# Software-pipelined weight preparation for the chunk-0 Strassen-style gate/up units, with a later start and new pacing

A Trainium2 kernel in Tile, reviewed for correctness before it was run.

## The reference

~~~python
import jax, jax.numpy as jnp
from jax import lax
import numpy as np
D_MODEL = 1024
BATCH = 1
SEQ = 1024
DEPTH = 1
DEC_BATCH = 1
DEC_SEQ = 32
PAST_LEN = 256
CHUNK = 64
HEAD_DIM = 64
H_MLSTM = 4
H_FOX = 8
G_GMLP = 4
D_MLSTM = H_MLSTM * HEAD_DIM
D_FOX = H_FOX * HEAD_DIM
D_GMLP = G_GMLP * HEAD_DIM
D_MIX = D_MLSTM + D_FOX + D_GMLP
MLP_CHUNK = 128
Q_BLOCK = 128
D_FF = ((8 * D_MODEL + 3 * 256 - 1) // (3 * 256)) * 256
IN_SIZES = (D_MLSTM, D_MLSTM, D_MLSTM, D_MLSTM, H_MLSTM, H_MLSTM, D_FOX, D_FOX, D_FOX, H_FOX, D_GMLP, D_GMLP)
N_IN = 4 * D_MLSTM + 2 * H_MLSTM + 3 * D_FOX + H_FOX + 2 * D_GMLP
ALPHA = (2 * DEPTH) ** 0.25
BETA = (8 * DEPTH) ** -0.25
LN_EPS = 1e-5
HN_EPS = 1e-6
FOX_SCALE = HEAD_DIM ** -0.5
kernel_name = "hybrid_mlstm_fox_gmlp_stream_step"
def _layer_norm(x, g, b):
    xf = x.astype(jnp.float32)
    mu = xf.mean(-1, keepdims=True)
    var = jnp.square(xf - mu).mean(-1, keepdims=True)
    return ((xf - mu) * lax.rsqrt(var + LN_EPS) * g + b).astype(x.dtype)
def _head_norm(h):
    mu = h.mean(-1, keepdims=True)
    var = jnp.square(h - mu).mean(-1, keepdims=True)
    return (h - mu) * lax.rsqrt(var + HN_EPS)
def _mlstm_chunk(carry, inp):
    C0, n0, m0 = carry
    q, k, v, li, lf = inp
    L = q.shape[1]
    bT = jnp.cumsum(lf, axis=1).transpose(0, 2, 1)
    liT = li.transpose(0, 2, 1)
    causal = jnp.tril(jnp.ones((L, L), bool))
    dmat = jnp.where(causal, bT[..., :, None] - bT[..., None, :] + liT[..., None, :], -jnp.inf)
    inter = m0[..., None] + bT
    m = jnp.maximum(inter, dmat.max(-1))
    w_intra = jnp.exp(dmat - m[..., None])
    w_inter = jnp.exp(inter - m)
    s = jnp.einsum('bthd,bshd->bhts', q, k) * w_intra
    num = (jnp.einsum('bhts,bshd->bthd', s, v)
           + jnp.einsum('bthk,bhkv->bthv', q, C0) * w_inter.transpose(0, 2, 1)[..., None])
    den = s.sum(-1) + jnp.einsum('bthk,bhk->bht', q, n0) * w_inter
    den = jnp.maximum(jnp.abs(den), jnp.exp(-m))
    h = num / den.transpose(0, 2, 1)[..., None]
    m_end = m[..., -1]
    w_end = jnp.exp(dmat[..., -1, :] - m_end[..., None])
    d0 = jnp.exp(inter[..., -1] - m_end)
    C1 = d0[..., None, None] * C0 + jnp.einsum('bhs,bshk,bshv->bhkv', w_end, k, v)
    n1 = d0[..., None] * n0 + jnp.einsum('bhs,bshk->bhk', w_end, k)
    return (C1, n1, m_end), h
def _mlstm(q, k, v, li, lf, state0, blk):
    B, S = q.shape[:2]
    nc = S // blk
    def to_blocks(a):
        return a.reshape(B, nc, blk, *a.shape[2:]).swapaxes(0, 1)
    final, h = lax.scan(_mlstm_chunk, state0,
                        (to_blocks(q), to_blocks(k), to_blocks(v), to_blocks(li), to_blocks(lf)))
    return h.swapaxes(0, 1).reshape(B, S, H_MLSTM, HEAD_DIM), final
def _fox_prompt(q, k, v, logf):
    B, S = q.shape[:2]
    nb = S // Q_BLOCK
    Ft = jnp.cumsum(logf, axis=1).transpose(0, 2, 1)
    qb = q.reshape(B, nb, Q_BLOCK, H_FOX, HEAD_DIM).swapaxes(0, 1)
    Fb = Ft.reshape(B, H_FOX, nb, Q_BLOCK).transpose(2, 0, 1, 3)
    pos_k = jnp.arange(S)
    def block(args):
        i, qi, Fi = args
        pos_q = i * Q_BLOCK + jnp.arange(Q_BLOCK)
        logits = (jnp.einsum('bthd,bshd->bhts', qi, k) * FOX_SCALE
                  + Fi[..., None] - Ft[:, :, None, :])
        logits = jnp.where(pos_k[None, :] <= pos_q[:, None], logits, -jnp.inf)
        p = jax.nn.softmax(logits, axis=-1)
        return jnp.einsum('bhts,bshd->bthd', p, v)
    out = lax.map(block, (jnp.arange(nb), qb, Fb))
    return out.swapaxes(0, 1).reshape(B, S, H_FOX, HEAD_DIM)
def _fox_sample(q, k, v, logf, k_c, v_c, logf_c):
    P, T = k_c.shape[1], q.shape[1]
    k_all = jnp.concatenate([k_c, k], axis=1)
    v_all = jnp.concatenate([v_c, v], axis=1)
    Ft = jnp.cumsum(jnp.concatenate([logf_c, logf], axis=1), axis=1).transpose(0, 2, 1)
    logits = (jnp.einsum('bthd,bshd->bhts', q, k_all) * FOX_SCALE
              + Ft[:, :, P:, None] - Ft[:, :, None, :])
    mask = jnp.arange(P + T)[None, :] <= (P + jnp.arange(T))[:, None]
    p = jax.nn.softmax(jnp.where(mask, logits, -jnp.inf), axis=-1)
    return jnp.einsum('bhts,bshd->bthd', p, v_all)
def _spatial_gate(u, vn, ws, bs):
    B, S, _ = u.shape
    L = min(S, MLP_CHUNK)
    w = jnp.where(jnp.tril(jnp.ones((L, L), bool)), ws[:, :L, :L], 0.0)
    vc = vn.reshape(B, S // L, L, G_GMLP, HEAD_DIM)
    z = jnp.einsum('gts,bnsgc->bntgc', w, vc) + bs[:, :L].T[None, None, :, :, None]
    return u * z.reshape(B, S, D_GMLP).astype(u.dtype)
def _layer(x, c, p, cache):
    (w_ada, b_ada, w_in, b_mlstm_i, b_mlstm_f, mlstm_norm_g, b_fox_f, gmlp_ln_g, gmlp_ln_b,
     gmlp_ws, gmlp_bs, w_o, ln1_g, ln1_b, w_gate, w_up, w_down, ln2_g, ln2_b) = p
    B, S, _ = x.shape
    dt = x.dtype
    f32 = jnp.float32
    mod = jax.nn.silu(c) @ w_ada + b_ada
    sh1, sc1, g1, sh2, sc2, g2 = jnp.split(mod[:, None, :], 6, axis=-1)
    h = x * (1 + sc1) + sh1
    split_at = np.cumsum(IN_SIZES)[:-1].tolist()
    mq, mk, mv, mo, mi, mf, fq, fk, fv, ff, gu, gv = jnp.split(h @ w_in, split_at, axis=-1)
    def heads(a, n):
        return a.reshape(B, S, n, HEAD_DIM).astype(f32)
    li = mi.astype(f32) + b_mlstm_i
    lf = jax.nn.log_sigmoid(mf.astype(f32) + b_mlstm_f)
    if cache is None:
        st0 = (jnp.zeros((B, H_MLSTM, HEAD_DIM, HEAD_DIM), f32),
               jnp.zeros((B, H_MLSTM, HEAD_DIM), f32),
               jnp.full((B, H_MLSTM), -jnp.inf, f32))
        blk = CHUNK
    else:
        st0 = (cache[3].astype(f32), cache[4].astype(f32), cache[5].astype(f32))
        blk = S
    hm, (C1, n1, m1) = _mlstm(heads(mq, H_MLSTM), heads(mk, H_MLSTM) * HEAD_DIM ** -0.5,
                              heads(mv, H_MLSTM), li, lf, st0, blk)
    hm = (_head_norm(hm) * mlstm_norm_g.reshape(H_MLSTM, HEAD_DIM)
          * jax.nn.sigmoid(heads(mo, H_MLSTM)))
    fk_h, fv_h = heads(fk, H_FOX), heads(fv, H_FOX)
    logf = jax.nn.log_sigmoid(ff.astype(f32) + b_fox_f)
    if cache is None:
        hf = _fox_prompt(heads(fq, H_FOX), fk_h, fv_h, logf)
    else:
        hf = _fox_sample(heads(fq, H_FOX), fk_h, fv_h, logf,
                         cache[0].astype(f32), cache[1].astype(f32), cache[2].astype(f32))
    vn = _layer_norm(gv, gmlp_ln_g, gmlp_ln_b)
    hg = _spatial_gate(gu, vn, gmlp_ws, gmlp_bs)
    mix = jnp.concatenate([hm.reshape(B, S, D_MLSTM).astype(dt),
                           hf.reshape(B, S, D_FOX).astype(dt), hg], axis=-1) @ w_o
    x = _layer_norm(ALPHA * x + (1 + g1) * mix, ln1_g, ln1_b)
    h = x * (1 + sc2) + sh2
    y = (jax.nn.silu(h @ w_gate) * (h @ w_up)) @ w_down
    x = _layer_norm(ALPHA * x + (1 + g2) * y, ln2_g, ln2_b)
    new = (fk_h.astype(dt), fv_h.astype(dt), logf.astype(dt),
           C1.astype(dt), n1.astype(dt), m1.astype(dt), vn)
    return x, new
def setup_inputs(seed: int = 0) -> dict:
    key = jax.random.key(seed)
    ks = jax.random.split(key, 40)
    cnt = [0]
    def nk():
        cnt[0] += 1
        return ks[cnt[0] - 1]
    def nrm(shape, s=1.0):
        return s * jax.random.normal(nk(), shape, jnp.float32)
    def uni(shape, lo, hi):
        return jax.random.uniform(nk(), shape, jnp.float32, lo, hi)
    return {
        'x_prompt': nrm((BATCH, SEQ, D_MODEL)),
        'x_sample': nrm((DEC_BATCH, DEC_SEQ, D_MODEL)),
        'cache_fox_k': nrm((DEPTH, DEC_BATCH, PAST_LEN, H_FOX, HEAD_DIM)),
        'cache_fox_v': nrm((DEPTH, DEC_BATCH, PAST_LEN, H_FOX, HEAD_DIM)),
        'cache_fox_logf': jax.nn.log_sigmoid(3.5 + nrm((DEPTH, DEC_BATCH, PAST_LEN, H_FOX))),
        'state_mlstm_C': nrm((DEPTH, DEC_BATCH, H_MLSTM, HEAD_DIM, HEAD_DIM), 0.5),
        'state_mlstm_n': nrm((DEPTH, DEC_BATCH, H_MLSTM, HEAD_DIM), 0.5),
        'state_mlstm_m': nrm((DEPTH, DEC_BATCH, H_MLSTM)),
        'c_prompt': nrm((BATCH, D_MODEL)),
        'c_sample': nrm((DEC_BATCH, D_MODEL)),
        'w_ada': nrm((DEPTH, D_MODEL, 6 * D_MODEL), 0.5 * D_MODEL ** -0.5),
        'b_ada': nrm((DEPTH, 6 * D_MODEL), 0.05),
        'w_in': nrm((DEPTH, D_MODEL, N_IN), D_MODEL ** -0.5),
        'b_mlstm_i': nrm((DEPTH, H_MLSTM), 0.1),
        'b_mlstm_f': uni((DEPTH, H_MLSTM), 3.0, 6.0),
        'mlstm_norm_g': 1.0 + nrm((DEPTH, D_MLSTM), 0.05),
        'b_fox_f': uni((DEPTH, H_FOX), 2.0, 5.0),
        'gmlp_ln_g': 1.0 + nrm((DEPTH, D_GMLP), 0.05),
        'gmlp_ln_b': nrm((DEPTH, D_GMLP), 0.05),
        'gmlp_ws': nrm((DEPTH, G_GMLP, MLP_CHUNK, MLP_CHUNK), MLP_CHUNK ** -0.5),
        'gmlp_bs': 1.0 + nrm((DEPTH, G_GMLP, MLP_CHUNK), 0.1),
        'w_o': nrm((DEPTH, D_MIX, D_MODEL), BETA * D_MIX ** -0.5),
        'ln1_g': 1.0 + nrm((DEPTH, D_MODEL), 0.05),
        'ln1_b': nrm((DEPTH, D_MODEL), 0.05),
        'w_gate': nrm((DEPTH, D_MODEL, D_FF), D_MODEL ** -0.5),
        'w_up': nrm((DEPTH, D_MODEL, D_FF), D_MODEL ** -0.5),
        'w_down': nrm((DEPTH, D_FF, D_MODEL), BETA * D_FF ** -0.5),
        'ln2_g': 1.0 + nrm((DEPTH, D_MODEL), 0.05),
        'ln2_b': nrm((DEPTH, D_MODEL), 0.05),
    }
def reference(x_prompt, x_sample, cache_fox_k, cache_fox_v, cache_fox_logf, state_mlstm_C, state_mlstm_n,
              state_mlstm_m, c_prompt, c_sample, w_ada, b_ada, w_in, b_mlstm_i, b_mlstm_f, mlstm_norm_g,
              b_fox_f, gmlp_ln_g, gmlp_ln_b, gmlp_ws, gmlp_bs, w_o, ln1_g, ln1_b, w_gate, w_up, w_down,
              ln2_g, ln2_b):
    xp, xs = x_prompt, x_sample
    new_p, new_s = [], []
    for l in range(DEPTH):
        p = (w_ada[l], b_ada[l], w_in[l], b_mlstm_i[l], b_mlstm_f[l], mlstm_norm_g[l], b_fox_f[l],
             gmlp_ln_g[l], gmlp_ln_b[l], gmlp_ws[l], gmlp_bs[l], w_o[l], ln1_g[l], ln1_b[l],
             w_gate[l], w_up[l], w_down[l], ln2_g[l], ln2_b[l])
        xp, st_p = _layer(xp, c_prompt, p, None)
        xs, st_s = _layer(xs, c_sample, p, (cache_fox_k[l], cache_fox_v[l], cache_fox_logf[l],
                                             state_mlstm_C[l], state_mlstm_n[l], state_mlstm_m[l]))
        new_p.append(st_p)
        new_s.append(st_s)
    def stk(lst, i):
        return jnp.stack([e[i] for e in lst], axis=0)
    return (xp, xs,
            stk(new_p, 0), stk(new_p, 1), stk(new_p, 2), stk(new_p, 3), stk(new_p, 4), stk(new_p, 5),
            stk(new_s, 0), stk(new_s, 1), stk(new_s, 2), stk(new_s, 3), stk(new_s, 4), stk(new_s, 5),
            stk(new_s, 6))
_drawn_inputs = setup_inputs
def setup_inputs(seed=0):
    import zlib
    import numpy as np
    out = dict(_drawn_inputs(seed))
    spreads = {}
    factors = {'cache_fox_logf': 31.829, 'mlstm_norm_g': 8.0, 'gmlp_bs': 3.118}
    for name, (base, spread) in spreads.items():
        noise = np.random.default_rng([zlib.crc32(name.encode()), seed]).standard_normal(out[name].shape)
        drawn = base * np.exp(spread * noise) if base else spread * noise
        out[name] = __import__('jax').numpy.asarray(drawn.astype(out[name].dtype))
    for name, factor in factors.items():
        out[name] = (out[name] * factor).astype(out[name].dtype)
    return out
~~~

## The kernel before

This version passed the check below.

Parts that the change does not touch are left out, as marked.

~~~python
from contextlib import ExitStack
import concourse.bass as bass
import concourse.tile as tile
from concourse import mybir
from concourse.masks import make_causal_mask, make_identity, make_upper_triangular
F32 = mybir.dt.float32
F32R = mybir.dt.float32r
AF = mybir.ActivationFunctionType
ALU = mybir.AluOpType
AX = mybir.AxisListType
PSUM = bass.MemoryType.PSUM
DRAM = bass.MemoryType.DRAM
P = 128
D = 1024
KT = 8
S = 1024
T = 1056
NS = 32
PAST = 256
GO = (0, 512)
GN = (512, 544)
QD = 2
MM = (((0, 256), (256, 512)), ((0, 272), (272, 544)))
LN = MM
WIDE = ((0, 512),)
GROUPS = ((0, 3), (3, 3), (6, 4), (10, 4), (14, 4), (18, 4))
WOB = 5
UPF = 0
LWE = 1
NB = (3, 2, 2)
PRE = 5
EB = 4
T1 = (0, 0, 0, 2)
XB, AB = (3, 6)
HPA = 200
MLB = (1, 2, 3, 4, 5)
RESE = "pp"
TAFF = ("aaaaaaaa", "aaaaaaav")
ORDER = "q0 f0 g q1 a f1 a g S q2 f2 k1p s a q3 f3 a v q4 f4 a q5 f5 o a m0 G0 q6 f6 a m1 G1p G2p q7 m2 f7 a m3 G3"
FP = (0, 1)
RAW = 3
WAKE = (10, 11)
WB = 3
FF = 22
SJ = 3
S0 = 3
PACE = 1.9
TS = 1
ALPHA = 2.0 ** 0.25
LN_EPS = 1e-5
HN_EPS = 1e-6
NEG = -1e30
def weave(*parts):
    parts = list(parts)
    while parts:
        for p in list(parts):
            if next(p, parts) is parts:
                parts.remove(p)
def f(ap):
    return ap.bitcast(F32)
class Kernel:
    def __init__(self, ctx, tc, d):
        self.ctx, self.tc, self.nc, self.d = ctx, tc, tc.nc, d
        self.n = 0
        self.phase = "start"
    def pool(self, name, bufs=1, ctx=None, **kw):
        if "space" not in kw:
            kw["reuse_waits"] = "tile"
        return (ctx or self.ctx).enter_context(self.tc.tile_pool(name=name, bufs=bufs, **kw))
    def t(self, pool, shape, dt=F32, tag=None, bufs=None):
        self.n += 1
        kw = {} if bufs is None else {"bufs": bufs}
        return pool.tile(shape, dt, tag=tag, name=f"{self.phase}_{tag}_{self.n}", **kw)
    def load(self, out, in_):
        self.lastload = self.nc.sync.dma_start(out, in_)
        return self.lastload
    def store(self, out, in_, eng=None):
        return (eng or self.nc.sync).dma_start(out, in_)
    def traced(self, part):
        n = len(self.nc.cur_bb.bb.instructions)
        next(part)
        return self.nc.cur_bb.bb.instructions[n:]
    def tie(self, ins, target, engines):
        for i in ins:
            if i.engine in engines and "DMA" not in type(i).__name__ and "Dma" not in type(i).__name__:
                self.tc.add_manual_dep(i, target.ins.name, mybir.DependencyInfo(
                    mybir.DependencyClass.NoSync, mybir.DependencyReason.SCHED_ONLY), reason="order")
    def weights(self, src, nk, ncol, eng=None, pool=None):
        nc = self.nc
        pool, width = (pool, 1024) if pool else (self.wp, 1056)
        out = []
        step = min(nk, 1056 // ncol)
        for k0 in range(0, nk, step):
            w = step * ncol
            raw = self.t(self.wp, [P, 1056], F32, "raw", RAW)
            self.load(raw[:, :w], src[:, k0 * ncol:k0 * ncol + w])
            hi = self.t(pool, [P, width], F32R, "whi", WB)
            lo = self.t(pool, [P, width], F32R, "wlo", WB)
            nc.scalar.copy(hi[:, :w], raw[:, :w])
            (eng or nc.vector).tensor_tensor(lo[:, :w], raw[:, :w], f(hi[:, :w]), ALU.subtract)
            self.raws = (self.raws if k0 else []) + [raw[:, k * ncol:(k + 1) * ncol] for k in range(step)]
            for k in range(step):
# ... lines 103 to 112 left out
    def constants(self):
# ... lines 114 to 116 left out
        self.colp = t([P, 92], "colp")
        self.ct = self.t(self.wp, [P, KT, 2], F32, "whi", WB)
        self.load(self.ct, d["cT"])
        self.ones32 = t([P, 32], "ones32")
# ... lines 121 to 145 left out
        self.cs = t([P, KT, 2], "cs")
        e = self.t(self.wp, [P, KT, 2], F32, "wlo", WB)
        nc.scalar.activation(e, self.ct, AF.Exp, scale=-1.0)
        nc.vector.tensor_scalar(e, e, 1.0, None, ALU.add)
# ... lines 150 to 155 left out
    def ada(self, units, pool, tag, bufs, ppool, ptag):
        self.phase = "ada"
        for _ in self.ada_parts(units, [self.ada_load(u, pool, tag, bufs) for u in units], ppool, ptag):
            pass
    def ada_load(self, u, pool, tag, bufs):
        raws = []
# ... lines 162 to 188 left out
    def ada_end(self, u, po):
        for half in range(2):
            self.nc.vector.tensor_scalar(self.mod[:, u, half, :], po[:, half, :],
                                         self.colp[:, 2 * u + half:2 * u + half + 1],
                                         1.0 if half == 1 or u >= 16 else 0.0, ALU.add, ALU.add)
        if u >= 16:
            self.nc.vector.tensor_scalar(self.mod[:, u], self.mod[:, u], 1.0 / ALPHA, None, ALU.mult)
# ... lines 196 to 233 left out
    def pinned(self, first, *engines):
        for e in engines:
            chain = [i for i in self.nc.cur_bb.bb.instructions[first:] if i.engine == e]
            for a, b in zip(chain, chain[1:]):
                self.tc.add_manual_dep(b, a.name, mybir.DependencyInfo(
                    mybir.DependencyClass.NoSync, mybir.DependencyReason.SCHED_ONLY), reason="pinned")
    def fm_first(self, src):
        nc = self.nc
        N = 384
# ... lines 243 to 260 left out
        def unit(k):
            ada[k] = self.ada_parts((k,), (araw[k],), self.pt, "t")
            next(ada[k])
        def split(k):
            hi, lo = (self.t(self.wp, [P, 1056], F32R, x, WB)[:, :2 * N] for x in ("whi", "wlo"))
            nc.scalar.copy(hi, raw[k])
# ... lines 267 to 408 left out
    def evac_gv(self, tt, ps, n):
# ... lines 410 to 421 left out
        if tt == 8:
            self.store(self.d["o_vn"], v[:n])
    def evac_qk(self, h, act=False):
        nc = self.nc
        def evac(o, n, ps):
# ... lines 427 to 489 left out
    def gates(self):
# ... lines 491 to 502 left out
        R = 36
# ... lines 504 to 583 left out
        A = scan[1][:, 64:]
        E = small(R, 2)
# ... lines 586 to 589 left out
        EI = small(R, 2, 9)
# ... lines 591 to 632 left out
    def mlstm(self, j):
        self.phase = "mlstm"
        nc, mx = self.nc, self.mx
        L = P if j < 8 else NS
        C = self.C if j < 8 else self.Cs
# ... lines 638 to 877 left out
    def sample_decay(self):
# ... lines 879 to 889 left out
        F, M = (t([72, N], x, 1)[64:72] for x in ("mw", "mb"))
# ... lines 891 to 896 left out
    def fox_sample(self):
# ... lines 898 to 900 left out
        N = PAST + NS
# ... lines 902 to 1006 left out
    KORDER = ((2, 3, 4, 6, 7, 5, 0, 1), (6, 7, 0, 1, 2, 3, 4, 5))
    def operand(self, c, pool):
        if c == 0:
            if 0 not in self.hh:
# ... lines 1011 to 1092 left out
    def ln1(self, c, st, a, b):
        self.phase = f"lna{c}"
        nc, z, hh, hl, sl = self.nc, self.z[c], self.hh[c][a], self.hl[c][a], slice(a, b)
        r, e = self.ln_stats(st, sl)
        if c == 0:
            yield from self.ln1_pairs(z, hh, hl, sl, r, e)
            return
        for k in range(KT):
# ... lines 1101 to 1109 left out
            if c:
                self.store(self.dh[c][:, k, sl], h)
            nc.scalar.copy(hh[:, k, :b - a], h)
            nc.vector.tensor_tensor(hl[:, k, :b - a], h, f(hh[:, k, :b - a]), ALU.subtract)
    def ln1_pairs(self, z, hh, hl, sl, r, e):
        nc, n = self.nc, sl.stop - sl.start
        two = lambda x: x.unsqueeze(1).to_broadcast([P, 2, n])
        last = None
        for k in range(0, KT, 2):
# ... lines 1119 to 1121 left out
            with self.tc.issue_after(last.ins) if last else ExitStack():
                nc.vector.tensor_tensor(zk, zk, two(r), ALU.mult)
            last = nc.vector.tensor_tensor(zk, zk, two(e), ALU.add)
            h = self.t(self.p2, [P, 544], F32, "sil", 2)[:, :2 * n].rearrange("p (k n) -> p k n", k=2)
            for i in range(2):
                nc.scalar.activation(h[:, i], zk[:, i], AF.Identity, bias=self.lnb[:, k + i, 0:1],
                                     scale=self.lng[:, k + i, 0:1])
            self.store(self.dh[0][:, k:k + 2, sl], h)
            nc.scalar.copy(hh[:, k:k + 2, :n], h)
            nc.vector.tensor_tensor(hl[:, k:k + 2, :n], h, f(hh[:, k:k + 2, :n]), ALU.subtract)
    def ln1_res(self, c):
        self.phase = f"lna{c}"
# ... lines 1134 to 1150 left out
    def up_weights(self, j):
        return [self.weights(self.d["w_gu"][j][:, i * 1024:(i + 1) * 1024], KT, P) for i in range(2)]
    def up(self, c, j, act, pool, cuts, w=None):
        self.phase = f"up{c}"
        nc, hh, hl = self.nc, self.hh[c], self.hl[c]
        ah, al = act[j] = [self.t(pool, [P, GN[c]], F32R, x, 5) for x in ("acth", "actl")]
        w = w or self.up_weights(j)
        for a, b in cuts:
            ps = []
            for i in range(2):
                p = self.t((self.pg, self.pu)[i], [P, 512], F32, self.utag[i])[:, :b - a]
                self.gemm(p, w[i], slice(0, P), lambda k: hh[a][:, k, :b - a], lambda k: hl[a][:, k, :b - a])
                ps.append(p)
                if i == 0:
# ... lines 1165 to 1173 left out
            nc.vector.tensor_tensor(s, ps[1], s, ALU.mult)
            nc.scalar.copy(ah[:, a:b], s)
            self.lastact = nc.vector.tensor_tensor(al[:, a:b], s, f(ah[:, a:b]), ALU.subtract)
            yield
            self.phase = f"up{c}"
    def sums(self):
        i = self.nsum
        self.nsum += 1
        blocks = lambda j: self.d["w_gu"][j].rearrange("p (b n) -> p b n", b=4)
        if i < FF - TS:
            with self.tc.issue_after(self.lastload.ins):
                self.store(self.dp[i], blocks(i)[:, 2:3].to_broadcast([P, 2, 512]))
        if GROUPS[-1][0] <= i - 1 < FF - TS:
            self.nc.gpsimd.dma_start(self.dp[i - 1], blocks(i - 1)[:, 0:4:3], accum_op=ALU.add)
    def sup_operand(self, c, ks):
        nc = self.nc
        n = GN[c] // 2
        if c:
            parts = [self.t(self.ph, [P, KT * 544], F32R, x, 1) for x in ("ah", "al")]
            pair = [[x[:, i:i + 2176].rearrange("p (k n) -> p k n", k=4) for x in parts] for i in (0, 2176)]
            self.T[c] = [[x[:, :, i:i + n] for x in q] for q in pair for i in (0, n)]
        else:
            new = lambda tag, w: [self.t(self.px, [P, 4, w], F32R, tag + x, 1) for x in "hl"]
            q, r, own = new("tx", 2 * n), new("ty", n), [x[0][n][:, 0:4, :n] for x in (self.hh, self.hl)]
            self.T[c] = [[x[:, :, i:i + n] for x in q] for i in (0, n)] + [r, own]
        a, b = slice(0, n), slice(n, 2 * n)
        def load(k):
            self.phase = "sup"
            if c:
                x, y = ((self.t(self.px, [P, 544], F32, z, 1) for z in ("c", "uv")) if k % 2 else
                        (f(self.t(self.px, [P, 544], F32R, z, 1)) for z in ("w2h", "w2l")))
            elif k % 2:
                z = self.t(self.px, [P, 1024], F32, "dp", 1)
                x, y = z[:, :512], z[:, 512:]
            else:
                x, y = (f(self.t(self.px, [P, 512], F32R, z, 1)) for z in ("w2h", "w2l"))
            self.load(x, self.dh[c][:, k])
            self.load(y, self.dh[c][:, k + 4])
            return x, y
        loaded = {k: load(k) for k in ks[:2]}
        yield
        for k in ks:
            self.phase = "sup"
            x, y = loaded.pop(k)
            tt = (nc.vector if c else nc.gpsimd).tensor_tensor
            tt(y[:, b], y[:, b], x[:, b], ALU.subtract)
            tt(x[:, b], x[:, a], x[:, b], ALU.subtract)
            tt(x[:, a], y[:, b], x[:, a], ALU.add)
            tt(y[:, a], x[:, a], y[:, a], ALU.subtract)
            for z, (h, l) in zip((x, y), pair) if c else ((x, q), (y[:, a], r)):
                nc.scalar.copy(h[:, k], z)
                nc.vector.tensor_tensor(l[:, k], z, f(h[:, k]), ALU.subtract)
            if k + 2 in ks:
                loaded[k + 2] = load(k + 2)
            yield
        if c:
            return
        self.phase = "sup"
        x = self.t(self.px, [P, 1024], F32, "dp", 1).rearrange("p (k n) -> p k n", k=4)
        self.load(x, self.dh[c][:, 0:4, b])
        for i, z in enumerate(("w2h", "w2l")):
            y = f(self.t(self.px, [P, 512], F32R, z, 1)).rearrange("p (k n) -> p k n", k=2)
            self.load(y, self.dh[c][:, 4 + 2 * i:6 + 2 * i, b])
            k = slice(2 * i, 2 * i + 2)
            nc.vector.tensor_tensor(y, y, x[:, k], ALU.subtract)
            h, l = own
            nc.scalar.copy(h[:, k], y)
            nc.vector.tensor_tensor(l[:, k], y, f(h[:, k]), ALU.subtract)
        yield
    def sup0(self, j, act, pool):
        self.phase = "sup"
        nc = self.nc
        tt, pp = nc.vector.tensor_tensor, nc.gpsimd.tensor_tensor
        hh, hl = self.hh[0], self.hl[0]
        ah, al = act[j] = [self.t(pool, [P, 512], F32R, x, 5) for x in ("acth", "actl")]
        raw = [self.t(self.wp, [P, 1056], F32, "raw", RAW)[:, :1024] for _ in range(2)]
        for i in range(2):
            self.load(raw[i], self.d["w_gu"][j][:, i * 1024:(i + 1) * 1024])
        lo, hi = slice(0, 512), slice(512, 1024)
        dp = self.t(self.px, [P, 1024], F32, "dp", 1)
        pp(dp[:, hi], raw[1][:, lo], raw[1][:, hi], ALU.add)
        pp(dp[:, lo], raw[1][:, lo], raw[0][:, lo], ALU.add)
        self.store(self.dp[j].rearrange("p b n -> p (b n)"), dp, nc.gpsimd)
        def split(h, l, x, eng):
            nc.scalar.copy(h, x)
            eng(l, x, f(h), ALU.subtract)
            return [(h[:, k * P:k * P + P], l[:, k * P:k * P + P]) for k in range(x.shape[1] // P)]
        big = lambda x, eng=tt: split(*(self.t(self.wp, [P, 1056], F32R, y, WB)[:, :1024] for y in ("whi", "wlo")), x, eng)
        w1 = big(raw[0])
        tt(raw[0][:, lo], raw[0][:, lo], dp[:, hi], ALU.add)
        tt(raw[0][:, hi], raw[0][:, hi], raw[0][:, lo], ALU.add)
        w3 = big(raw[0])
        w4 = big(dp, pp)
        w2 = split(*(self.t(self.px, [P, 512], F32R, x, 1) for x in ("w2h", "w2l")), raw[1][:, hi], tt)
        own = lambda t, k0: tuple(lambda k, x=x: x[t][:, k0 + k, :256] for x in (hh, hl))
        com = lambda i: tuple(lambda k, x=x: x[:, k] for x in self.T[0][i])
        a, b = slice(0, 256), slice(256, 512)
        banks = []
        def prod(w, x):
            if len(banks) % 2 == 0:
                banks.append(self.t(self.pg, [P, 512], F32, "g"))
                ps = banks[-1][:, a]
            else:
                banks.append(None)
                ps = banks[-2][:, b]
            self.pace(1.44)
            self.gemm(ps, w, slice(0, P), *x)
            return ps
        u1 = self.t(self.p2, [P, 272], F32, "tmp", 4)[:, :256]
        x = self.t(self.p2, [P, 544], F32, "sil", 2)[:, :512]
        uv = self.t(self.px, [P, 512], F32, "uv", 1)
        nc.scalar.copy(u1, prod(w1[:4], own(0, 0)))
        tt(x[:, a], prod(w1[4:], own(0, 4)), u1, ALU.add)
        tt(uv[:, a], u1, prod(w3[:4], com(0)), ALU.subtract)
        tt(uv[:, b], prod(w4[4:], com(1)), uv[:, a], ALU.add)
        tt(x[:, b], prod(w3[4:], own(256, 4)), uv[:, b], ALU.add)
        s = self.t(self.p2, [P, 544], F32, "sil", 2)[:, :512]
        nc.scalar.activation(s, x, AF.Exp, scale=-1.0)
        nc.scalar.activation(s, s, AF.Ln, bias=self.one)
        nc.scalar.activation(s, s, AF.Exp, scale=-1.0)
        tt(s, x, s, ALU.mult)
        two = lambda y: y.rearrange("p (t n) -> p t n", t=2)
        tt(two(uv), prod(w4[:4], com(3)).unsqueeze(1).to_broadcast([P, 2, 256]), two(uv), ALU.add)
        tt(uv[:, a], prod(w2, com(2)), uv[:, a], ALU.add)
        nc.vector.scalar_tensor_tensor(uv, uv, -1.0, s, ALU.mult, ALU.mult)
        nc.scalar.copy(ah, uv)
        self.lastact = tt(al, uv, f(ah), ALU.subtract)
    def own_again(self):
        self.phase = "sup"
        for k in range(4):
            r = self.t(self.p2, [P, 272], F32, "tmp", 4)[:, :256]
            self.load(r, self.dh[0][:, k, 256:])
            h, l = (x[0][256][:, k, :256] for x in (self.hh, self.hl))
            self.nc.scalar.copy(h, r)
            self.nc.vector.tensor_tensor(l, r, f(h), ALU.subtract)
    def sup(self, j, act, pool):
        self.phase = "sup"
        nc = self.nc
        tt = nc.vector.tensor_tensor
        hh, hl = self.hh[1], self.hl[1]
        ah, al = act[j] = [self.t(pool, [P, GN[1]], F32R, x, 5) for x in ("acth", "actl")]
        raw = [self.t(self.wp, [P, 1056], F32, "raw", RAW)[:, :1024] for _ in range(2)]
        raw.append(self.t(self.px, [P, 544], F32, "w2", 1)[:, :512])
        self.load(raw[0], self.d["w_gu"][j][:, :1024])
        self.load(raw[1], self.dp[j].rearrange("p b n -> p (b n)"))
        self.load(raw[2], self.d["w_gu"][j][:, 1536:])
        lo, hi = slice(0, 512), slice(512, 1024)
        def split(h, l, x):
            nc.scalar.copy(h, x)
            tt(l, x, f(h), ALU.subtract)
            return [(h[:, k * P:k * P + P], l[:, k * P:k * P + P]) for k in range(x.shape[1] // P)]
        big = lambda x: split(*(self.t(self.wp, [P, 1056], F32R, y, WB)[:, :1024] for y in ("whi", "wlo")), x)
        w1 = big(raw[0])
        tt(raw[0][:, lo], raw[0][:, lo], raw[1][:, hi], ALU.add)
        tt(raw[0][:, hi], raw[0][:, hi], raw[0][:, lo], ALU.add)
        w3 = big(raw[0])
        w4 = big(raw[1])
        w2 = split(*(self.t(self.px, [P, 544], F32R, x, 1)[:, :512] for x in ("w2h", "w2l")), raw[2])
        own = lambda t, k0: (lambda k: hh[t][:, k0 + k], lambda k: hl[t][:, k0 + k])
        com = lambda i: tuple(lambda k, x=x: x[:, k] for x in self.T[1][i])
        n = [0]
        def prod(w, x):
            n[0] += 1
            ps = self.t((self.pg, self.pu)[n[0] % 2], [P, 512], F32, self.utag[n[0] % 2])[:, :272]
            self.gemm(ps, w, slice(0, P), *x)
            return ps
        a, b = slice(0, 272), slice(272, 544)
        u1 = self.t(self.p2, [P, 272], F32, "tmp", 4)
        x = self.t(self.p2, [P, 544], F32, "sil", 2)
        uv = self.t(self.px, [P, 544], F32, "uv", 1)
        c = self.t(self.px, [P, 544], F32, "c", 1)
        nc.scalar.copy(u1, prod(w1[:4], own(0, 0)))
        tt(x[:, a], prod(w1[4:], own(0, 4)), u1, ALU.add)
        tt(uv[:, a], u1, prod(w3[:4], com(0)), ALU.subtract)
        tt(uv[:, b], prod(w4[4:], com(1)), uv[:, a], ALU.add)
        tt(x[:, b], prod(w3[4:], own(272, 4)), uv[:, b], ALU.add)
        s = self.t(self.p2, [P, 544], F32, "sil", 2)
        nc.scalar.activation(s, x, AF.Exp, scale=-1.0)
        nc.scalar.activation(s, s, AF.Ln, bias=self.one)
        nc.scalar.activation(s, s, AF.Exp, scale=-1.0)
        tt(s, x, s, ALU.mult)
        two = lambda y: y.rearrange("p (t n) -> p t n", t=2)
        tt(two(c), prod(w4[:4], com(3)).unsqueeze(1).to_broadcast([P, 2, 272]), two(uv), ALU.add)
        tt(c[:, a], prod(w2, com(2)), c[:, a], ALU.add)
        nc.vector.scalar_tensor_tensor(c, c, -1.0, s, ALU.mult, ALU.mult)
        nc.scalar.copy(ah, c)
        self.lastact = tt(al, c, f(ah), ALU.subtract)
    def last_weights(self, dst, units):
        nc = self.nc
        j0, nj = GROUPS[-1]
        w = nj * 256
        out = {}
        for i, (hi, lo) in zip(units, dst):
            raw = self.t(self.wp, [P, 1056], F32, "raw", RAW)
            self.load(raw[:, :w], self.d["w_dn"][i][:, j0 * 256:(j0 + nj) * 256])
            nc.scalar.copy(hi, raw[:, :w])
            (nc.gpsimd if LWE else nc.vector).tensor_tensor(lo, raw[:, :w], f(hi), ALU.subtract)
            out[i] = [(hi[:, k * 256:(k + 1) * 256], lo[:, k * 256:(k + 1) * 256]) for k in range(nj)]
        return out
    def down(self, c, g, act, cuts, st=None, kept=None, turns=iter(())):
        j0, nj = GROUPS[g]
        for m in st["order"] if st else range(KT):
            self.phase = f"dn{c}"
            if kept:
                w = kept[m // 2]
            elif m % 2 == 0:
                w = self.weights(self.d["w_dn"][m // 2][:, j0 * 256:(j0 + nj) * 256], nj, 256)
            for a, b in cuts:
                p = self.t((self.pg, self.pu)[m % 2], [P, 512], F32, self.utag[m % 2])
                self.gemm(p[:, :b - a], w, slice(m % 2 * P, m % 2 * P + P), lambda k: act[j0 + k][0][:, a:b],
                          lambda k: act[j0 + k][1][:, a:b])
                self.sublayer_end(c, self.z[c], m, p, "g2", st, a, b)
            next(turns, None)
    def ln2(self, c, st, a, b, aff, late=False):
        self.phase = f"lnb{c}"
# ... lines 1389 to 1404 left out
        for k in range(KT):
# ... lines 1406 to 1418 left out
            k0 = k if k >= 6 and c else k - k % 2
            if k % 2 or k0 == k and k >= 6 and c:
                (nc.scalar if k in self.scq else nc.sync).dma_start(
                    self.d["o_yT"][k0:k + 1, :, GO[c] + a:GO[c] + b].rearrange("k p n -> p k n"), z[:, k0:k + 1, sl])
            yield
    def mixers(self):
# ... lines 1425 to 1428 left out
        for h in range(8):
# ... lines 1430 to 1437 left out
            while parts:
                for p in list(parts):
                    if next(p, parts) is parts:
                        parts.remove(p)
                    else:
                        yield
    def paced(self, us):
        while True:
            yield self.pace(us)
    def pace(self, us):
        phase = self.phase
        self.debt += us
# ... lines 1450 to 1453 left out
    def run(self):
# ... lines 1455 to 1471 left out
        self.scq = ()
        self.nsum = GROUPS[-1][0]
        self.dmix = [t([P, KT, GN[c]], f"dmix{c}") for c in range(2)]
        self.pg = self.pool("pg", NB[0], space=PSUM)
# ... lines 1476 to 1478 left out
        self.po = self.pool("po", 1, ctx=s3, space=PSUM)
        self.wp = self.pool("wp")
        self.constants()
        self.ph = self.pool("ph")
# ... lines 1483 to 1493 left out
        self.col = self.t(self.cst, [P, 9, 4, 4], F32, "col")
        w2, w3 = d["w_in"], d["w_in_f"]
        s0 = ExitStack()
        self.p0 = self.pada = self.pool("p0", ctx=s0)
# ... lines 1498 to 1501 left out
        s0.close()
        after = ExitStack()
        after.enter_context(tc.issue_after(self.lastx.ins))
        self.load(self.rowp, d["rowp"][:, 0:272])
        self.load(self.rowq, d["rowp"][:, 272:784])
# ... lines 1507 to 1510 left out
        self.pl = self.pada = self.pool("pl", ctx=sl)
        w1 = d["w_in_v"]
        rest = [18, 19] + list(range(8, 16))
        def more(n):
            for u in rest[:n]:
                self.ada((u,), self.pl, "late", 2, self.pt, "t")
            del rest[:n]
        more(T1[0])
        se = ExitStack()
        pe = self.pool("pe", ctx=se, side="right")
        def group(units):
            def go():
                first = len(nc.cur_bb.bb.instructions)
                target = self.lastmm
                for _ in self.ada_parts(units, raws, self.pt, "t"):
                    pass
                self.tie(nc.cur_bb.bb.instructions[first:], target, (mybir.EngineType.PE,))
                self.phase = "tm"
            raws = [self.ada_load(u, pe, "early", EB) for u in units]
            return go
        self.tm_unit(w1[0], 264, self.evac_v(0))
        self.tm_unit(w1[1], 264, self.evac_v(1), between={0: group((16, 17))})
        se.close()
        s2 = ExitStack()
        self.mx = self.pool("mx0", ctx=s2)
        more(T1[2])
        gates = self.gates()
        next(gates)
        more(T1[3])
        self.foxbufs = (2, 2, 2, 2, 3)
        self.heads = {}
        def emit(x):
            eng = nc.gpsimd if x[-1] == "p" else nc.vector
            x = x.rstrip("p")
            i = int(x[1:] or 0)
            if x[0] == "g":
                next(gates, None)
                return ()
            if x[0] == "f":
# ... lines 1550 to 1554 left out
            elif x[0] == "k":
                self.fm_unit(w3[0], self.evac_mqk(3, 0.125), eng=eng)
            elif x[0] == "S":
                self.sample_decay()
            elif x[0] == "G":
                self.tm_unit(w2[2 + i % 2], 256, (self.evac_gv, self.evac_gmlp)[i % 2],
                             range(4 * (i // 2), 4 + i // 2 * 5), eng=eng)
            elif x[0] == "s":
                self.mlstm_states()
            elif x[0] == "a":
                more(1)
            else:
                self.tm_unit(w2["vo".index(x)], 256, self.evac_raw((self.dmv, self.dmo)["vo".index(x)]), eng=eng)
            return ()
        for x in ORDER.split():
            if x[0] in "fm" and HPA:
                with tc.high_priority(HPA):
                    weave(*[iter(emit(y)) for y in x.split("+")])
            else:
                weave(*[iter(emit(y)) for y in x.split("+")])
        after.close()
        self.nextm = 4
        s2.close()
        sl.close()
        self.pz = self.pool("pz")
        self.p2 = self.pool("p2")
        self.hh, self.hl, self.z = {}, {}, {}
        self.operand(0, self.ph)
        with tc.issue_after(self.lastq.ins):
            self.wo_mix(0, self.KORDER[0][:6])
        for h in range(QD, PRE):
            self.fm_unit(w3[1 + h], self.evac_qk(h), (1,))
        self.wo_mix(0, self.KORDER[0][6:])
        self.z[0] = self.t(self.pz, [P, KT, GN[0]], F32, "z0", 1)
        sn = ExitStack()
        self.pn = self.pool("pn", ctx=sn)
        self.ln_consts()
        st = self.ln_begin(nc.vector)
        with ExitStack() as s7:
            pw = self.pool("pw", ctx=s7)
            kept = {}
            weave(self.wo_range(st, *MM[0][0], range(KT), kept, pw))
            del kept[0], kept[1]
            weave(self.wo_range(st, *MM[0][1], (2, 6, 7, 3, 4, 5, 0, 1), kept, pw), self.ln1(0, st, *MM[0][0]))
        weave(self.ln1(0, st, *MM[0][1]))
        with ExitStack() as s7:
            pq = self.pada = self.pool("pq", ctx=s7)
            for u, h in enumerate(range(PRE, 8)):
                self.fm_unit(w3[1 + h], self.evac_qk(h, True), (1,))
                if u:
                    self.ada((18 + 2 * u, 19 + 2 * u), pq, "late", 6, self.pt, "t")
        self.ln1_res(0)
        sn.close()
        s1.close()
        s4 = ExitStack()
        self.mx = self.pool("mx1", ctx=s4, side="right")
        self.foxbufs = (2, 1, 1, 1, 2)
        self.mix = self.mixers()
        self.debt = -3.0
        next(self.mix)
        s5 = ExitStack()
        pa = self.pool("pa0", ctx=s5)
        s6 = ExitStack()
        self.px = self.pool("px0", ctx=s6)
        operand = self.sup_operand(0, range(4))
        self.pu, self.utag = self.pg, "gg"
        act = {}
        last = len(GROUPS) - 1
        for g, (j0, nj) in enumerate(GROUPS):
            if g == WOB:
                s3.close()
                self.pu, self.utag = self.pool("pu", 3, space=PSUM), "gu"
                pb = self.pb = self.pool("pb", side="right")
                weave(self.up(0, j0 + 1, act, pa, MM[0]))
                self.operand(1, pb)
                with tc.issue_after(self.lastz.ins):
                    self.wo_mix(1, self.KORDER[1])
                stb = self.ln_begin(nc.gpsimd)
                self.wo(1, stb, MM[1], nc.vector, pb)
                self.operand(1, pb)
                def norm():
                    for a, b in MM[1]:
                        yield from self.ln1(1, stb, a, b)
                self.sums()
                def fill():
                    for j in range(j0 + 2, j0 + nj):
                        self.sums()
                        yield from self.up(0, j, act, pa, MM[0])
                weave(fill(), norm())
                continue
            for j in range(j0 + (g > 0), j0 + nj + (g < last)):
                if S0 <= j < GROUPS[-1][0]:
                    self.sup0(j, act, pa)
                    continue
                if j == GROUPS[-1][0]:
                    self.own_again()
                for _ in self.up(0, j, act, pa, WIDE if 0 < j < GROUPS[-1][0] else MM[0]):
                    self.pace(5.7 if 0 < j < GROUPS[-1][0] else 2.85)
                if j < S0:
                    with tc.issue_after(self.lastact.ins):
                        next(operand, None)
                        next(operand, None)
            if g == WOB - 1:
                for _ in self.mix:
                    pass
                s6.close()
                s4.close()
                self.pn = self.pool("pn", side="right")
                st = self.ln_begin(nc.gpsimd, sum=False)
                self.down(0, g, act, WIDE, st)
            else:
                self.down(0, g, act, WIDE, turns=self.paced(nj * 0.71))
        st.update(pivot=False, sum=True)
        self.down(0, last, act, MM[0], st)
        self.ln1_res(1)
        self.st0 = st
        s5.close()
        pa = self.pool("pa1")
        act = {}
        self.px = self.pool("px")
        operand = self.sup_operand(1, range(4))
        next(operand)
        def norm0():
            for a, b in LN[0]:
                yield from self.ln2(0, self.st0, a, b, "aaaaaaaa")
        norm0 = norm0()
        turns = [1, 1, 2, 2, 2, 1] * 2
        for g, (j0, nj) in enumerate(GROUPS):
            for j in range(j0 + (g > 0), min(j0 + nj + (g < last), FF - TS)):
                if self.nsum <= FF - TS:
                    self.sums()
                if j >= SJ:
                    self.sup(j, act, pa)
                    with tc.issue_after(self.lastact.ins):
                        for _ in range(turns.pop(0) if turns else 0):
                            next(norm0, None)
                    continue
                for i, _ in enumerate(self.up(1, j, act, pa, MM[1])):
                    if 0 < 2 * j + i // 2 < 5 and i % 2:
                        with tc.issue_after(self.lastact.ins):
                            next(operand, None)
            if g < last:
                st = self.ln_begin(nc.gpsimd, sum=False) if g == last - 1 else None
                self.down(1, g, act, MM[1], st)
        st.update(pivot=False, sum=True, order=(4, 5, 6, 7, 0, 1, 2, 3))
        n = nj * 256
        t = self.t(self.pz, [P, 4, n], F32R, "z0", 1)
        w = self.last_weights(((t[:, 0], t[:, 1]), (t[:, 2], t[:, 3])), (2, 3))
        act2 = dict(act)
        for half, (a, b) in enumerate(LN[1][::-1]):
            if half == 0:
                wt = {j: self.up_weights(j) for j in range(FF - TS, FF)}
            for j in range(FF - TS, FF):
                weave(self.up(1, j, (act, act2)[half], pa, ((a, b),), wt[j]))
            if half:
                st["late"] = st["order"][6:]
            else:
                h, l = (self.t(pb, [P, KT * 272], F32R, f"{x}{a}", 1) for x in ("ah", "al"))
                w.update(self.last_weights(((h[:, :n], l[:, :n]), (h[:, n:2 * n], l[:, n:2 * n])), (0, 1)))
            self.down(1, last, (act, act2)[half], ((a, b),), st, w, end if half else iter(()))
            self.scq = (6,) if half else ()
            end = self.ln2(1, st, a, b, TAFF[half], True)
            if half:
                weave(end)
            else:
                next(end)
def build(tc, d):
    with ExitStack() as ctx:
        Kernel(ctx, tc, d).run()
_OUTS = {
# ... lines 1725 to 1728 left out
def _layout(inputs):
# ... lines 1730 to 1732 left out
    def units(w, ncol):
        K, N = w.shape
# ... lines 1735 to 1754 left out
    w = g["w_in"][0]
    mq, mk, mv, mo, mi, mf, fq, fk, fv, ff, gu, gv = np.split(
        w, np.cumsum([256, 256, 256, 256, 4, 4, 512, 512, 512, 8, 256]).tolist(), axis=1)
    a["w_in_v"] = np.concatenate([units(np.concatenate([fv[:, :256], mi, mf], axis=1), 264),
# ... lines 1759 to 1763 left out
    a["w_o"] = units(g["w_o"][0], 128)
    a["w_gu"] = np.concatenate([units(g["w_gate"][0], 128), units(g["w_up"][0], 128)], axis=-1)
    a["w_dn"] = units(g["w_down"][0], 256)
    a["wsT"] = g["gmlp_ws"][0].transpose(2, 0, 1)
# ... lines 1768 to 1777 left out
def _collect(r):
# ... lines 1779 to 1782 left out
    def state(C, m):
        C = np.stack([C[64 * i:64 * i + 64, :, 65 * i:65 * i + 65] for i in range(2)])
        C = C.transpose(2, 0, 1, 3).reshape(1, 1, 4, 64, 65)
# ... lines 1786 to 1792 left out
def program(arrays):
    import concourse.bacc as bacc
    nc = bacc.Bacc("TRN2", target_bir_lowering=False, num_devices=1, dynamic_dma_scratch_size=4096)
    d = {k: nc.dram_tensor(k, v.shape, mybir.dt.from_np(v.dtype), kind="ExternalInput").ap()
         for k, v in arrays.items()}
    for k, s in _OUTS.items():
        d[k] = nc.dram_tensor(k, s, F32, kind="ExternalOutput").ap()
# ... lines 1800 to 1809 left out
~~~

## The change

The change splits `sup0` in two. `sup_prep` is a generator that loads, combines and splits one unit's weights in five stages, and `sup0` holds the products and the combine. While unit j multiplies, `sup0` advances unit j+1's preparation through `then()`, each stage after the first coming just after the products that free its buffers. At group borders the new `turns` runs four stages under the tail of `down`. The fast form now starts at unit 4 (`S0 = 4`), the `w2` product moves earlier, and the pacing is retuned.

~~~diff
--- before.py
+++ after.py
@@ -42,10 +42,11 @@
 WAKE = (10, 11)
 WB = 3
 FF = 22
 SJ = 3
-S0 = 3
-PACE = 1.9
+S0 = 4
+PACE = 1.7
+W4 = lambda nc: nc.gpsimd
 TS = 1
 ALPHA = 2.0 ** 0.25
 LN_EPS = 1e-5
 HN_EPS = 1e-6
@@ -1239,63 +1240,86 @@
             h, l = own
             nc.scalar.copy(h[:, k], y)
             nc.vector.tensor_tensor(l[:, k], y, f(h[:, k]), ALU.subtract)
         yield
-    def sup0(self, j, act, pool):
-        self.phase = "sup"
+    def sup_prep(self, j):
         nc = self.nc
         tt, pp = nc.vector.tensor_tensor, nc.gpsimd.tensor_tensor
-        hh, hl = self.hh[0], self.hl[0]
-        ah, al = act[j] = [self.t(pool, [P, 512], F32R, x, 5) for x in ("acth", "actl")]
-        raw = [self.t(self.wp, [P, 1056], F32, "raw", RAW)[:, :1024] for _ in range(2)]
-        for i in range(2):
-            self.load(raw[i], self.d["w_gu"][j][:, i * 1024:(i + 1) * 1024])
         lo, hi = slice(0, 512), slice(512, 1024)
-        dp = self.t(self.px, [P, 1024], F32, "dp", 1)
-        pp(dp[:, hi], raw[1][:, lo], raw[1][:, hi], ALU.add)
-        pp(dp[:, lo], raw[1][:, lo], raw[0][:, lo], ALU.add)
-        self.store(self.dp[j].rearrange("p b n -> p (b n)"), dp, nc.gpsimd)
         def split(h, l, x, eng):
             nc.scalar.copy(h, x)
             eng(l, x, f(h), ALU.subtract)
             return [(h[:, k * P:k * P + P], l[:, k * P:k * P + P]) for k in range(x.shape[1] // P)]
         big = lambda x, eng=tt: split(*(self.t(self.wp, [P, 1056], F32R, y, WB)[:, :1024] for y in ("whi", "wlo")), x, eng)
-        w1 = big(raw[0])
+        self.phase = "sup"
+        w = self.w[j] = {}
+        raw = [self.t(self.wp, [P, 1056], F32, "raw", RAW)[:, :1024] for _ in range(2)]
+        for i in range(2):
+            self.load(raw[i], self.d["w_gu"][j][:, i * 1024:(i + 1) * 1024])
+        dp = self.t(self.px, [P, 1024], F32, "dp", 1)
+        pp(dp[:, hi], raw[1][:, lo], raw[1][:, hi], ALU.add)
+        pp(dp[:, lo], raw[1][:, lo], raw[0][:, lo], ALU.add)
+        self.store(self.dp[j].rearrange("p b n -> p (b n)"), dp, nc.gpsimd)
+        yield
+        self.phase = "sup"
+        w[1] = big(raw[0])
+        yield
+        self.phase = "sup"
+        w[2] = split(*(self.t(self.px, [P, 512], F32R, x, 1) for x in ("w2h", "w2l")), raw[1][:, hi], tt)
+        yield
+        self.phase = "sup"
         tt(raw[0][:, lo], raw[0][:, lo], dp[:, hi], ALU.add)
         tt(raw[0][:, hi], raw[0][:, hi], raw[0][:, lo], ALU.add)
-        w3 = big(raw[0])
-        w4 = big(dp, pp)
-        w2 = split(*(self.t(self.px, [P, 512], F32R, x, 1) for x in ("w2h", "w2l")), raw[1][:, hi], tt)
+        w[3] = big(raw[0])
+        yield
+        self.phase = "sup"
+        w[4] = big(dp, W4(nc).tensor_tensor)
+        yield
+    def sup0(self, j, act, pool, after):
+        self.phase = "sup"
+        nc = self.nc
+        tt = nc.vector.tensor_tensor
+        hh, hl, w = self.hh[0], self.hl[0], self.w.pop(j)
+        ah, al = act[j] = [self.t(pool, [P, 512], F32R, x, 5) for x in ("acth", "actl")]
         own = lambda t, k0: tuple(lambda k, x=x: x[t][:, k0 + k, :256] for x in (hh, hl))
         com = lambda i: tuple(lambda k, x=x: x[:, k] for x in self.T[0][i])
         a, b = slice(0, 256), slice(256, 512)
         banks = []
         def prod(w, x):
+            self.pace(1.44)
             if len(banks) % 2 == 0:
                 banks.append(self.t(self.pg, [P, 512], F32, "g"))
                 ps = banks[-1][:, a]
             else:
                 banks.append(None)
                 ps = banks[-2][:, b]
-            self.pace(1.44)
             self.gemm(ps, w, slice(0, P), *x)
             return ps
+        def then():
+            next(after, None)
+            self.phase = "sup"
         u1 = self.t(self.p2, [P, 272], F32, "tmp", 4)[:, :256]
         x = self.t(self.p2, [P, 544], F32, "sil", 2)[:, :512]
         uv = self.t(self.px, [P, 512], F32, "uv", 1)
-        nc.scalar.copy(u1, prod(w1[:4], own(0, 0)))
-        tt(x[:, a], prod(w1[4:], own(0, 4)), u1, ALU.add)
-        tt(uv[:, a], u1, prod(w3[:4], com(0)), ALU.subtract)
-        tt(uv[:, b], prod(w4[4:], com(1)), uv[:, a], ALU.add)
-        tt(x[:, b], prod(w3[4:], own(256, 4)), uv[:, b], ALU.add)
+        then()
+        nc.scalar.copy(u1, prod(w[1][:4], own(0, 0)))
+        tt(x[:, a], prod(w[1][4:], own(0, 4)), u1, ALU.add)
+        then()
+        m7 = prod(w[2], com(2))
+        then()
+        tt(uv[:, a], u1, prod(w[3][:4], com(0)), ALU.subtract)
+        tt(uv[:, b], prod(w[4][4:], com(1)), uv[:, a], ALU.add)
+        tt(uv[:, a], m7, uv[:, a], ALU.add)
+        tt(x[:, b], prod(w[3][4:], own(256, 4)), uv[:, b], ALU.add)
+        then()
         s = self.t(self.p2, [P, 544], F32, "sil", 2)[:, :512]
         nc.scalar.activation(s, x, AF.Exp, scale=-1.0)
         nc.scalar.activation(s, s, AF.Ln, bias=self.one)
         nc.scalar.activation(s, s, AF.Exp, scale=-1.0)
         tt(s, x, s, ALU.mult)
         two = lambda y: y.rearrange("p (t n) -> p t n", t=2)
-        tt(two(uv), prod(w4[:4], com(3)).unsqueeze(1).to_broadcast([P, 2, 256]), two(uv), ALU.add)
-        tt(uv[:, a], prod(w2, com(2)), uv[:, a], ALU.add)
+        tt(two(uv), prod(w[4][:4], com(3)).unsqueeze(1).to_broadcast([P, 2, 256]), two(uv), ALU.add)
+        then()
         nc.vector.scalar_tensor_tensor(uv, uv, -1.0, s, ALU.mult, ALU.mult)
         nc.scalar.copy(ah, uv)
         self.lastact = tt(al, uv, f(ah), ALU.subtract)
     def own_again(self):
@@ -1618,8 +1642,15 @@
         self.px = self.pool("px0", ctx=s6)
         operand = self.sup_operand(0, range(4))
         self.pu, self.utag = self.pg, "gg"
         act = {}
+        self.w, prep = {}, None
+        def turns(us, prep):
+            for m in range(8):
+                self.pace(us)
+                for _ in range(4 if m == 6 else 0):
+                    next(prep, None)
+                yield
         last = len(GROUPS) - 1
         for g, (j0, nj) in enumerate(GROUPS):
             if g == WOB:
                 s3.close()
@@ -1643,18 +1674,24 @@
                 weave(fill(), norm())
                 continue
             for j in range(j0 + (g > 0), j0 + nj + (g < last)):
                 if S0 <= j < GROUPS[-1][0]:
-                    self.sup0(j, act, pa)
+                    if prep is None:
+                        prep = self.sup_prep(j)
+                    for _ in prep:
+                        pass
+                    more = j + 1 < min(j0 + nj + 1, GROUPS[-1][0])
+                    prep = self.sup_prep(j + 1) if more else None
+                    self.sup0(j, act, pa, prep or iter(()))
                     continue
                 if j == GROUPS[-1][0]:
                     self.own_again()
                 for _ in self.up(0, j, act, pa, WIDE if 0 < j < GROUPS[-1][0] else MM[0]):
                     self.pace(5.7 if 0 < j < GROUPS[-1][0] else 2.85)
                 if j < S0:
                     with tc.issue_after(self.lastact.ins):
-                        next(operand, None)
-                        next(operand, None)
+                        for _ in range(2 if j < 3 else 6):
+                            next(operand, None)
             if g == WOB - 1:
                 for _ in self.mix:
                     pass
                 s6.close()
@@ -1662,9 +1699,11 @@
                 self.pn = self.pool("pn", side="right")
                 st = self.ln_begin(nc.gpsimd, sum=False)
                 self.down(0, g, act, WIDE, st)
             else:
-                self.down(0, g, act, WIDE, turns=self.paced(nj * 0.71))
+                if S0 <= j0 + nj + 1 < GROUPS[-1][0]:
+                    prep = self.sup_prep(j0 + nj + 1)
+                self.down(0, g, act, WIDE, turns=turns(nj * 0.71, prep or iter(())))
         st.update(pivot=False, sum=True)
         self.down(0, last, act, MM[0], st)
         self.ln1_res(1)
         self.st0 = st
~~~

## The check

The check is the build for the chip, then a run in the instruction-level simulator with its race detector on. The run must end, and the outputs must be finite and agree with the reference within bounds. The ways it can end:

A. it passes
B. a data race: two accesses to the same memory (SBUF, PSUM or DRAM) that nothing orders, a PSUM bank conflict among them
C. a semaphore race: a wait that different increments can meet, or an increment or clear that is not ordered with a wait and can change what the wait sees
D. deadlock or hang: instructions wait on each other for ever, whether the build finds the cycle, the simulator stops, or the run times out
E. NaN or inf turns up in an output or on the way
F. wrong values: finite, but they differ from the reference by more than the check allows
G. a read of memory that was never written or still holds another tile's data, or an access out of bounds
H. the build refuses the kernel: no space, an operand or instruction that the hardware rules do not allow, or a check of the builder such as low-precision accumulation
I. the chip stops the program with an error

## The review, before the run

**Weight slots in `wp` (`whi`/`wlo`, 3 each).** On entry to `sup0(j)`, w1, w3 and w4 hold all three.
- w1(j+1) is split at the second `then()`, after both w1 products.
- w3(j+1) is split at the fourth, after both w3 products.
- w4(j+1) is split at the fifth, after `prod(w[4][:4], com(3))`.

Each new tile waits only on readers already emitted. There are five `then()` calls and five yields. In `down`, the four stages run after m=6: one weight pair plus w1 and w3 makes three, and w4 follows after m=7. No slot cycle.

**`raw`, `dp`, `w2h`, `w2l`.** All readers of dp(j) (the store, the raw[0] add, the w4 split) are emitted in prep j, before stage A of j+1. `w2h`/`w2l` are rewritten after `m7 = prod(w[2], com(2))`. Safe.

**PSUM.** Seven products use four tiles of tag `g` over three slots. The fourth tile reuses the bank of `u1`/`x[:, a]`, whose reads are already emitted. m7 shares a bank with the next product. That product's first matmul clears bits and not data (the Trainium skill, "PSUM — Partial Sum Buffer"), and m7's group is complete. Safe.

**Algebra.** `uv[:, b]` takes `uv[:, a]` before m7 is added, and `x[:, b]` uses only `uv[:, b]`. The result equals the old order.

**Names and trips.** `more` and `turns` are rebound in `run` only after the other use is over. Prepared units are 4; 5, 6; 7; 8–10; 11; 12–14; 15; 16, 17. Each is consumed once and `self.w.pop(j)` always finds its key.

**The moved start, `S0 = 4`: two consumers did not move with it.**

1. *DRAM `self.dp[3]`.* Chunk 1 still has `SJ = 3`. Its first group covers j = 0..3, so `if j >= SJ: self.sup(j, act, pa)` runs for j = 3 and executes `self.load(raw[1], self.dp[j].rearrange("p b n -> p (b n)"))`.
   - Two places in the shown code write `self.dp`. One is the prep store `self.store(self.dp[j]..., dp, nc.gpsimd)`, now for j = 4..17. The other is `sums()`, which starts at `self.nsum = GROUPS[-1][0]` = 18 and covers 18..20.
   - The old `sup0(3)` wrote entry 3. Unit 3 now goes through `up`, which is given no reason to write it.
   - So `sup(3)` loads a scratch tensor with no producer. Its contents go into w3 and w4, then `act[3]`, then every chunk-1 output through `down`. With unwritten memory filled with NaN, this cannot stay quiet.

2. *The chunk-0 operand at j = 3.* `sup_operand(0, range(4))` has six yields: one after the first loads, four in the k loop, one after the `own` overwrite.
   - `range(2 if j < 3 else 6)` still spends two at each of j = 0, 1, 2, so the sixth falls after j = 2. The six at j = 3 do nothing.
   - That sixth step writes h[4+k] − h[k] into `self.hh[0][256][:, 0:4]`.
   - `up(0, 3, ..., WIDE)` then reads `hh[0][:, k, :512]`. It must cover the same storage, since `ln1` fills the halves separately. Half of unit 3's contraction for tokens 256–511 is therefore wrong. `own_again` repairs this only before j = 18.
   - These values are finite, so this shows only in the final comparison.

The first fault is met earlier, when the never-written tensor is read. If the framework does not refuse that read, the same bytes surface as NaN. If the unseen table of `dp` tensors starts at `S0`, the build stops on the missing entry.

Least trust: `S0 = 4` beside `SJ = 3`, at the `self.dp[j]` load in `sup`.

Chances: A 2%, B 1%, C 1%, D 4%, E 25%, F 6%, G 53%, H 7%, I 1%.

Forecast: G

## The result

The version produced NaN or inf.

~~~text
NonfiniteError: start_dp3_14_70 has 131072 nan elements, 100%
~~~

## Why

**The fault.** `S0` decides which unit's `sup0` work first writes the scratch tensor `self.dp[j]`. `SJ` decides which unit's `sup` first reads it. The change moves `S0 = 3` to `S0 = 4` and leaves `SJ = 3`.

**Who writes `self.dp`.** Two places in the shown code do.
- `sup_prep(j)` runs `self.store(self.dp[j].rearrange("p b n -> p (b n)"), dp, nc.gpsimd)`. It is created only for j with `S0 <= j < GROUPS[-1][0]`, now 4 to 17.
- `sums()` starts at `self.nsum = GROUPS[-1][0]`, which is 18, stores entry i while `i < FF - TS`, and later adds into entry i - 1, so it covers 18 to 20.

Before the change, `sup0(3)` stored entry 3. Now `S0 <= j` is false at j = 3, so unit 3 of chunk 0 goes through `self.up(0, j, ...)`, which in the shown lines writes no `dp`.

**Who reads entry 3.** In chunk 1, the first group is `(0, 3)`. Its loop runs from 0 to min(0 + 3 + 1, 21) − 1, that is j = 0..3. At j = 3 the test `if j >= SJ:` holds. `sup(3)` then runs `self.load(raw[1], self.dp[j].rearrange("p b n -> p (b n)"))`.

**The message.** `start_dp3_14_70` carries the phase `start` and `dp3`, which fits entry 3 of that table. The loads use 2 × 512 columns on 128 partitions: 128 × 1024 = 131072. All of them are NaN, "100%". That is a tensor nobody wrote, holding the simulator's fill, rather than a computation that overflowed. In `sup(3)`, `raw[1]` enters w3 through `tt(raw[0][:, lo], raw[0][:, lo], raw[1][:, hi], ALU.add)` and becomes w4 whole, so `act[3]` would follow.

**Smallest repair (not run).** Set `S0 = 3` again and keep the rest. Unit 3 is then prepared on entry, because `prep` is None there. `more` is false at j = 3 (4 < min(4, 18) fails), and the group border prepares unit 4. Entry 3 has its producer again. This cures the missing write, and no `up` then reads the chunk-0 operand between its last step and the first `sup0`.

`SJ = 4` (not run) would remove the reader of entry 3, and with it this message if the tool complained at the load. It leaves a second suspicion open. `sup_operand(0, range(4))` yields six times. `range(2 if j < 3 else 6)` spends all six by the end of j = 2. The last step overwrites the first four rows of `self.hh[0][256]` with differences before `up(0, 3, ..., WIDE)` reads chunk 0's operand.

Raising `S0` while keeping both right (not run) needs a writer for entry 3 or `SJ = 4`, plus the last operand step held back until after unit 3's `up`.

**Not part of this message.** The five-stage split, the earlier `m7`, the `turns` generator, `PACE` and `W4` do not decide whether entry 3 is written.

**Not settled.** The message does not say whether the tool complained at the load or in a scan of the tensor, nor what the 70 in the name counts; if the entry was made by `t`, whose names end in `self.n`, the 14 is that count of tiles. The code that creates the `dp` tensors is left out. The second suspicion would give finite errors, and no run here reaches them. It assumes that `hh[0][0]` at width 512 and `hh[0][256]` share storage, which left-out lines decide. Nor does the run vouch for the new pipeline.

## On a chip

Yes, by the code: `sup(3)` would load whatever the DRAM scratch held before, and build w3, w4 and `act[3]` from it, so chunk 1's output (tokens 512 on, the sample stream included) would be wrong. Nothing shown says what bytes fresh DRAM holds, so the error might be finite and vary from run to run instead of NaN.

## The review in hindsight

The review named the cause, the untouched `SJ = 3` beside `S0 = 4`, and counted out the load of entry 3 with no producer, but it forecast G and gave E 25%.

The step that went wrong is the weight put on the two branches of "If the framework does not refuse that read, the same bytes surface as NaN." The chances took a refusal as about twice as likely as NaN. The review had already written "With unwritten memory filled with NaN, this cannot stay quiet." For this DRAM scratch tensor the run gave the NaN report, not a refusal. `dp[3]` is a float32 entry in DRAM and no shown line puts any data there, so the fill is what the load meets. Asking which of the two rules covers a scratch tensor written by nobody would have reversed the two chances.

Its fallback sentence, "the same bytes surface as NaN", was the actual outcome. The second fault it raised, the operand overwritten before unit 3, is neither confirmed nor refuted by this run.

## What to carry to other kernels

When a constant that starts one pass is moved, search for every other pass that relies on what that pass left behind, and list by index who writes and who reads each scratch entry. Here the writers covered 4..17 and 18..20 while a reader began at 3. A tensor reported as 100% NaN, with a size equal to one whole scratch entry, suggests a missing writer first, so look up the writers of that entry. Under a simulator that fills unwritten memory with NaN, expect such a gap in a float32 DRAM scratch tensor to show up as NaN.
